# A change to a kernel

A Trainium2 kernel in Tile. Each change is traced through the code before it is run; then its result is given, and at the end why.

## The inputs

From the reference program:

~~~python
D_MODEL = 2048
BATCH = 1
SEQ = 256
DEPTH = 1
CHUNK = 64
Q_BLOCK = 128
PLE_DIM = 256
NORM_EPS = 1e-6
RW_HEADS = 16
RW_HEAD_DIM = 64
RW_WIDTH = RW_HEADS * RW_HEAD_DIM
RW_DECAY_LORA = 64
RW_A_LORA = 64
RW_GATE_LORA = 160
RW_GN_EPS = 64e-5
RW_COLS = 3 * RW_WIDTH + RW_DECAY_LORA + RW_A_LORA + RW_GATE_LORA
RW_SPLITS = (RW_WIDTH, 2 * RW_WIDTH, 3 * RW_WIDTH, 3 * RW_WIDTH + RW_DECAY_LORA, 3 * RW_WIDTH + RW_DECAY_LORA + RW_A_LORA)
MLA_HEADS = 8
MLA_Q_RANK = 512
MLA_KV_RANK = 512
MLA_NOPE = 128
MLA_ROPE = 64
MLA_V = 128
MLA_COLS = MLA_Q_RANK + MLA_KV_RANK + MLA_ROPE
ROPE_BASE = 10000.0
GATE_COLS = 2 * D_MODEL
IN_COLS = RW_COLS + MLA_COLS + GATE_COLS
D_FF = 5632
CONV_W = 3
kernel_name = 'hybrid_rwkv7_mla_convffn_block'
~~~

The reference program's inputs, by name, type and shape:

~~~text
x: float32 [1, 256, 2048]
p: float32 [1, 1, 256, 256]
positions: int32 [1, 256]
pre_mix_norm: float32 [1, 2048]
w_in: float32 [1, 2048, 8544]
rw_mu: float32 [1, 3360]
rw_w0: float32 [1, 1024]
rw_w2: float32 [1, 64, 1024]
rw_a0: float32 [1, 1024]
rw_a2: float32 [1, 64, 1024]
rw_g2: float32 [1, 160, 1024]
rw_k_k: float32 [1, 1024]
rw_k_a: float32 [1, 1024]
rw_r_k: float32 [1, 16, 64]
rw_lnx_w: float32 [1, 1024]
rw_lnx_b: float32 [1, 1024]
mla_q_norm: float32 [1, 512]
mla_w_q_up: float32 [1, 512, 1536]
mla_kv_norm: float32 [1, 512]
mla_w_kv_up: float32 [1, 512, 2048]
w_branch_rw: float32 [1, 1024, 2048]
w_branch_mla: float32 [1, 1024, 2048]
w_out: float32 [1, 2048, 2048]
post_mix_norm: float32 [1, 2048]
pre_ffn_norm: float32 [1, 2048]
w_up: float32 [1, 2048, 11264]
conv_w: float32 [1, 3, 11264]
conv_b: float32 [1, 11264]
w_down: float32 [1, 5632, 2048]
post_ffn_norm: float32 [1, 2048]
w_ple: float32 [1, 256, 2048]
w_ple_gate: float32 [1, 2048, 2048]
ple_norm: float32 [1, 2048]
~~~

## The kernel

This version passes the check below. Parts that the changes do not touch are left out, as marked.

~~~python
from contextlib import ExitStack, nullcontext
from itertools import chain
import numpy as np
import concourse.bass as bass
import concourse.tile as tile
from concourse import mybir
F32 = mybir.dt.float32
F32R = mybir.dt.float32r
I32 = mybir.dt.int32
AF = mybir.ActivationFunctionType
ALU = mybir.AluOpType
AX = mybir.AxisListType
PSUM = bass.MemoryType.PSUM
P = 128
T = 256
D = 2048
KB = D // P
C = 64
NCH = T // C
NPAIR = 8
NFF = 44
WC = 1024
NH = 8
DS = float(np.exp(-0.5))
STEP, CHUNK, SUB = 2.4, 2.8, 1.56
NONE, READY, FREE, HOLD, AHEAD, TAIL = 0, 2, 3, 5, 6, 7
INV_FREQ = [1.0, 0.7498942017555237, 0.5623413324356079, 0.4216965138912201, 0.3162277638912201, 0.23713737726211548,
            0.17782793939113617, 0.1333521455526352, 0.10000000149011612, 0.0749894231557846, 0.05623413249850273,
            0.04216964915394783, 0.03162277489900589, 0.023713737726211548, 0.017782794311642647, 0.013335213996469975,
            0.009999999776482582, 0.007498942315578461, 0.005623413249850273, 0.0042169648222625256,
            0.003162277629598975, 0.0023713738191872835, 0.0017782794311642647, 0.0013335214462131262,
            0.0010000000474974513, 0.0007498941849917173, 0.000562341301701963, 0.0004216965171508491,
            0.0003162277571391314, 0.00023713737027719617, 0.00017782794020604342, 0.0001333521504420787]
_VEC = [("g_pre", 16), ("g_ffn", 16), ("mu", 27), ("w0", 8), ("a0", 8), ("k_k", 8), ("k_a", 8), ("r_k", 8),
        ("lnx_w", 8), ("lnx_b", 8), ("q_norm", 4), ("kv_norm", 4), ("cw0", 88), ("cw1", 88), ("cw2", 88), ("cb", 88)]
VO, _n = {}, 0
for _k, _w in _VEC:
    VO[_k] = _n
    _n += _w
NV = _n
_CST = [("ident", 128), ("bones", 128), ("gmask", 128), ("lm", 32), ("m16", 4), ("m32", 2), ("i16", 16),
        ("smask", 256), ("hsel", 2)]
_CSM = [("ones", 2), ("amask", 384), ("freq", 1)]
# ... lines 44 to 51 left out
NM = _n
def _consts():
    c, mc = np.zeros((128, NC_), np.float32), np.zeros((128, NM), np.float32)
    def put(k, a):
        d, o = (c, CO) if k in CO else (mc, MO)
        d[:, o[k]:o[k] + a.shape[1]] = a
    i = np.arange(128)
# ... lines 59 to 75 left out
    put("freq", np.tile(np.array(INV_FREQ, np.float32), 4)[:, None])
    return c, mc
_TWO_PI = 2.0 * np.pi
def _bits(v, n):
    m, e = np.frexp(v)
    return float(np.ldexp(np.floor(m * 2 ** n), e - n))
# ... lines 82 to 85 left out
MAGIC = 12582912.0
PIMAX = 3.1415925
def hybrid_block(tc, A):
# ... lines 89 to 95 left out
    cp = es.enter_context(tc.tile_pool(name="cp", bufs=1))
    cst = cp.tile([P, NC_], F32, name="cst")
    vec = cp.tile([P, NV], F32, name="vec")
    def V(k, i=0, n=1):
        return vec[:, VO[k] + i:VO[k] + i + n]
    def K(k, i=0, n=128):
        return cst[:, CO[k] + i:CO[k] + i + n]
    st = cp.tile([P, 64], F32, name="st")
    sp = es.enter_context(tc.tile_pool(name="sp", bufs=4))
    wp = es.enter_context(tc.tile_pool(name="wp", bufs=2))
    nch = [0]
    def wchunk(ap, k, keep=None):
        nch[0] += 1
        h, l = [], []
        with tc.high_priority(None if nch[0] > 8 else 0):
            raw = wp.tile([P, WC], F32, name="raw", bufs=3)
            nc.sync.dma_start(raw[:], ap)
            for c in range(0, WC, 512):
                if keep is None:
                    hi = wp.tile([P, 512], F32R, name="hi", bufs=5)
                    lo = wp.tile([P, 512], F32R, name="lo", bufs=5)
                else:
                    hi, lo = keep(c // 512)
                nc.scalar.copy(hi[:], raw[:, c:c + 512])
# ... lines 120 to 122 left out
        def cols(s):
            def at(i, c, n):
                c += i * (WC // k)
                return s[c // 512][:, c % 512:c % 512 + n]
            return at
        return cols(h), cols(l)
    def split(hi, lo, src):
        act(hi, src, AF.Copy)
        tt(out=lo, in0=src, in1=hi.bitcast(F32), op=ALU.subtract)
    def fm(ps, parts, cols, first, last):
        for x, (hi, lo, mov) in enumerate(parts):
            for i in range(len(mov)):
                for c, col in enumerate(cols):
                    mm(ps[:, c, :], hi(i, col, P), mov[i][2], start=first and x == 0 and i == 0, stop=False)
        for x, (hi, lo, mov) in enumerate(parts):
            for i in range(len(mov)):
                for c, col in enumerate(cols):
                    mm(ps[:, c, 0:T], lo(i, col, P), mov[i][0], start=False,
                       stop=last and x == len(parts) - 1 and i == len(mov) - 1)
    def fm3(ps, hi, lo, cols, mov, first, last):
        n, m = len(mov), len(cols)
        for i in range(n):
            for c, col in enumerate(cols):
                f, l = first and c == 0 and i == 0, last and c == m - 1 and i == n - 1
                mm(ps[:, c, :], hi(i, col, P), mov[i][:, 0:T], start=f, stop=False)
                mm(ps[:, c, :], hi(i, col, P), mov[i][:, T:2 * T], start=False, stop=False)
                mm(ps[:, c, :], lo(i, col, P), mov[i][:, 0:T], start=False, stop=l)
            yield 1
    def tm(ps, hi, lo, sta, first, last, tok=(0, 1)):
        n = len(sta)
        for i in range(n):
            f, l = first and i == 0, last and i == n - 1
            for t in tok:
                h, x = sta[i][:, t * P:t * P + P], sta[i][:, T + t * P:T + t * P + P]
                for g, b in enumerate(ps[t]):
                    mm(b[:], h, hi(i, g * 512, 512), start=f, stop=False)
                for g, b in enumerate(ps[t]):
                    mm(b[:], h, lo(i, g * 512, 512), start=False, stop=False)
                for g, b in enumerate(ps[t]):
                    mm(b[:], x, hi(i, g * 512, 512), start=False, stop=l)
    RA, RB = 1.681914091, 0.703952253
    def rsqrt(dst, v, w):
        t, p = w
        ts(out=dst.bitcast(I32), in0=v.bitcast(I32), scalar1=-0.5, scalar2=float(0x5F1FFFF9), op0=ALU.mult, op1=ALU.add)
        if dst.shape[1] == 1:
            ts(out=t, in0=dst, scalar1=dst, scalar2=v, op0=ALU.mult, op1=ALU.mult)
        else:
            tt(out=t, in0=dst, in1=dst, op=ALU.mult)
            tt(out=t, in0=t, in1=v, op=ALU.mult)
        stt(out=dst, in0=t, scalar=-RA / RB, in1=dst, op0=ALU.add, op1=ALU.mult)
        if dst.shape[1] == 1:
            ts(out=t, in0=dst, scalar1=dst, scalar2=v, op0=ALU.mult, op1=ALU.mult)
        else:
            tt(out=t, in0=dst, in1=dst, op=ALU.mult)
            tt(out=t, in0=t, in1=v, op=ALU.mult)
        ts(out=p, in0=t, scalar1=-0.375 * RB ** 5, scalar2=1.25 * RB ** 3, op0=ALU.mult, op1=ALU.add)
        tt(out=p, in0=p, in1=t, op=ALU.mult)
        stt(out=dst, in0=p, scalar=-1.875 * RB, in1=dst, op0=ALU.add, op1=ALU.mult)
    def rstd_col(dst, ss, n):
        v = sp.tile([P, 6], F32, name="rv")
        w = dst.shape[1]
        ts(out=v[:, 0:w], in0=ss, scalar1=1.0 / n, scalar2=1e-6, op0=ALU.mult, op1=ALU.add)
        rsqrt(dst, v[:, 0:w], (v[:, 2:2 + w], v[:, 4:4 + w]))
    def to_fm(ptile, dst, rows, gain, kbs):
        for k in range(kbs[0], kbs[1], 2):
            ps = ptile("tr")
            for kb in (k, k + 1):
                o = ps[:, (kb - k) * T:(kb - k) * T + T]
                for t in range(2):
                    nc.tensor.transpose(o[:, t * P:t * P + P], rows[:, t, kb * P:kb * P + P], ident)
                if gain is not None:
                    g = V(gain, kb)
                    a = act(dst[kb][0], o, AF.Copy, scale=g)
                    v = stt(out=dst[kb][1], in0=o, scalar=g, in1=dst[kb][0].bitcast(F32),
                            op0=ALU.mult, op1=ALU.subtract)
            if gain is None:
                o = ps[:].rearrange("p (k t) -> p k t", k=2)
                hi, lo = (two(dst[k][x], dst[k + 1][x]) for x in range(2))
# ... lines 201 to 205 left out
    big = es.enter_context(tc.tile_pool(name="big", bufs=1))
    def act_tile(nm, o=0):
        t = big.tile([P, KB * 2 * T + 128], F32R, name=nm, tag="act")
        return [(t[:, x:x + T], t[:, x + T:x + 2 * T], t[:, x:x + 2 * T]) for x in range(o, o + KB * 2 * T, 2 * T)]
    def two(a, b):
        return bass.AP(a.tensor, a.offset, [a.ap[0], [b.offset - a.offset, 2], a.ap[1]])
    def row_tile(nm, s, shape=None, dt=F32):
        return big.tile(shape or [P, 2, D], dt, name=nm, tag=f"row{s}")
    def y_tile(nm):
        return row_tile(nm, 1, [P, 16 * T + 128], F32R)[:, 8:8 + 16 * T].rearrange("p (b t) -> p b t", b=8)
    uT = act_tile("uT", 8)
    psd = esp.enter_context(tc.tile_pool(name="psd", bufs=4, space=PSUM))
    pss = esp.enter_context(tc.tile_pool(name="pss", bufs=2, space=PSUM))
    nsm = [0]
    def small(nm, par=None):
        if par is None:
            par = nsm[0] % 2
            nsm[0] += 1
        return pss.tile([P, 512], F32, name=nm, tag=f"s{par}")
    xT = row_tile("xT", 0, [P, KB, T])
    def x_load(eng, kb, n):
        eng.dma_start(xT[:, kb:kb + n, :], A["xT"][kb // 4].rearrange("p (k t) -> p k t", k=4)[:, kb % 4:kb % 4 + n, :])
    def x_split(kb):
        g = V("g_pre", kb)
        act(uT[kb][0], xT[:, kb, :], AF.Copy, scale=g)
        stt(out=uT[kb][1], in0=xT[:, kb, :], scalar=g, in1=uT[kb][0].bitcast(F32),
            op0=ALU.mult, op1=ALU.subtract)
    def x_part(q):
        x_load(nc.sync, 4 * q, 4)
        for kb in range(4 * q, 4 * q + 4):
            x_split(kb)
    xn = row_tile("xn", 1)
    xr = A["x"].rearrange("(t p) d -> p t d", p=P)
    def stat_part(i):
        t, c = i // 2, slice(i % 2 * 1024, i % 2 * 1024 + 1024)
        x = xn[:, t, c]
        nc.sync.dma_start(x, xr[:, t, c])
        act(x, x, AF.Square, accum_out=st[:, i:i + 1])
    umov = [b[2] for b in uT]
    es_z = ExitStack()
    zp = es_z.enter_context(tc.tile_pool(name="zp", bufs=2, side="right"))
    es_e = ExitStack()
    mp = es_e.enter_context(tc.tile_pool(name="mp", bufs=1))
    mp.tile([P, 8], F32, name="off")
    def e1(nm, shape=None, dt=F32):
        return mp.tile(shape or [P, T], dt, name=nm, tag="e1", bufs=5)
    def e2(nm, shape=None, dt=F32):
        return mp.tile(shape or [P, 2 * T], dt, name=nm, tag="e2", bufs=17)
    def dense(mov, chunks, kc, ahead=None, cols=(0, P)):
        ps = psd.tile([P, 2, T], F32, name="d")
        n = len(chunks)
        for q, ap in enumerate(chunks):
            if ahead is not None:
                ahead(q)
            hi, lo = early.pop() if early else wchunk(ap, kc)
            yield from fm3(ps, hi, lo, cols, mov[kc * q:kc * q + kc], q == 0, q == n - 1)
        return ps
    def win_duo(i, ahead=None):
        return dense(umov, [A["w_in"][i, q] for q in range(4)], 4, ahead)
    def run(g):
        while True:
            try:
                next(g)
            except StopIteration as e:
                return e.value
    def weave(chains, work, units):
        due = 0.0
        while chains:
            chains = [g for g in chains if next(g, None) is not None]
            due += units
            while due >= 1.0:
                due -= 1.0
                next(work, None)
    def evac(out, ps, **k):
        with tc.high_priority():
            act(out, ps, AF.Copy, **k)
    def rw_mix(ps, i, dst, nb=2):
        with tc.high_priority():
            for c in range(nb):
                act(dst[:, c, :], ps[:, c, :], AF.Copy, scale=omu[:, i + c:i + c + 1])
                stt(out=dst[:, c, 1:T], in0=ps[:, c, 0:T - 1], scalar=V("mu", i + c), in1=dst[:, c, 1:T],
                    op0=ALU.mult, op1=ALU.add)
    def scaled(out, ps, nb=2):
        evac(out, ps)
        tt(out=out, in0=out, in1=rsb[:].unsqueeze(1).to_broadcast([P, nb, T]), op=ALU.mult)
    def bcast(col, dst):
        rb = e1("rb", [P, 2, P])
        for t in range(2):
            act(rb[:, t, :], col[:, t:t + 1].to_broadcast([P, P]), AF.Copy)
        rs = small("rs")
        for t in range(2):
            nc.tensor.transpose(rs[:, t * P:t * P + P], rb[:, t, :], ident)
        if dst is None:
            return rs[:, 0:T]
        act(dst, rs[:, 0:T], AF.Copy)
    def latent(duos):
        z = [e2("lat", [P, 2, T]) for h in range(2)]
        pq = small("ssq")
        for h in range(2):
# ... lines 305 to 307 left out
            for t in range(2):
                for c in range(2):
                    f = h == 0 and t == 0 and c == 0
                    mm(pq[:, 2 * t:2 * t + 2], sq[:, c, t * P:t * P + P], KM("ones", 2), start=f,
                       stop=h == 1 and t == 1 and c == 1)
        return z, pq
    def latent_norm(z, pq, gain):
        s2 = sp.tile([P, 2], F32, name="s2")
        ss = sp.tile([P, 2], F32, name="ss")
# ... lines 317 to 332 left out
    for _ in range(9):
        mm(pw[:, 0:P], warm[:, 0:P], warm[:, 0:P], start=True, stop=True)
    raw = wp.tile([P, WC], F32, name="raw", bufs=3)
# ... lines 336 to 345 left out
    for c in range(2):
        x_split(c)
        hi = wp.tile([P, 512], F32R, name="hi", bufs=5)
        lo = wp.tile([P, 512], F32R, name="lo", bufs=5)
# ... lines 350 to 355 left out
    cm = mp.tile([P, NM], F32, name="cm")
    def KM(k, n=128, i=0):
        return cm[:, MO[k] + i:MO[k] + i + n]
    def first(q):
        if q:
            x_part(q)
    pos_i = e1("pos_i", dt=I32)
    def second(q):
        if q == 0:
            nc.sync.dma_start(cst[:, 0:P], A["cst"][:, 0:P])
        elif q == 1:
            nc.sync.dma_start(pos_i[:], A["positions"].partition_broadcast(P))
        elif q == 3:
            stat_part(0)
    def third(q):
        if q == 0:
            nc.sync.dma_start(cm[:], A["cm"])
        elif q % 2:
            stat_part(1 + q // 2)
    def fourth(q):
        if q == 0:
            nc.sync.dma_start(vec[:, KB:], A["vec"][:, KB:])
        elif q == 1:
            stat_part(3)
        elif q == 2:
            nc.sync.dma_start(cst[:, P:NC_], A["cst"][:, P:NC_])
    def by_turns(gens, n):
        out = {}
        while len(out) < len(gens):
            for g in gens:
                for _ in range(n):
                    if g not in out:
                        try:
                            next(g)
                        except StopIteration as e:
                            out[g] = e.value
        return [out[g] for g in gens]
# ... lines 393 to 396 left out
    cosT = mp.tile([P, T], F32, name="cosT")
    sinT = mp.tile([P, T], F32, name="sinT")
# ... lines 399 to 401 left out
    def reduce_by(dst, src, period, shift):
        nt = e1("nt")
        ts(out=nt[:], in0=src, scalar1=1.0 / (_TWO_PI * period), scalar2=shift, op0=ALU.mult, op1=ALU.add)
        ts(out=nt[:], in0=nt[:], scalar1=MAGIC, scalar2=None, op0=ALU.add)
        ts(out=nt[:], in0=nt[:], scalar1=MAGIC, scalar2=None, op0=ALU.subtract)
        for i, c in enumerate((PI1, PI2, PI3, PI4)):
            stt(out=dst, in0=nt[:], scalar=-c * period, in1=src if i == 0 else dst, op0=ALU.mult, op1=ALU.add)
    reduce_by(ang[:], ang[:], 16384.0, 0.0)
    red = e1("red")
# ... lines 411 to 418 left out
    hw0 = cp.tile([P, 8], F32, name="hw0")
    ha0 = cp.tile([P, 8], F32, name="ha0")
    oka = cp.tile([P, 8], F32, name="oka")
# ... lines 422 to 424 left out
    omu = cp.tile([P, 27], F32, name="omu")
# ... lines 426 to 431 left out
    LM = zp.tile([P, 7, T], F32R, name="LM", bufs=1)
    akv = latent(lat[2:4])
    ps = run(dense(umov, [A["w_in1"][q] for q in range(2)], 8, cols=(0,)))
    rsb = mp.tile([P, T], F32, name="rsb")
# ... lines 436 to 448 left out
    zz = [[zp.tile([P, 2, T], F32, name="z0")], [], [], []]
# ... lines 450 to 464 left out
    Q = [slice(32 * i, 32 * i + 32) for i in range(4)]
    for i in (0, 2):
        ts(out=sinT[Q[i]], in0=sinT[Q[i]], scalar1=-1.0, scalar2=None, op0=ALU.mult)
    kpe = [mp.tile([P, T], F32, name=f"kpe{i}") for i in range(2)]
# ... lines 469 to 478 left out
    def up2(ap, lat):
        ps = yield from dense(lat, [ap], 4)
        o = e2("upo", [P, 2, T])
        evac(o[:], ps[:])
        return o
    def u_part(q):
        for kb in range(4 * q, 4 * q + 4):
            stt(out=xT[:, kb, :], in0=xT[:, kb, :], scalar=V("g_pre", kb), in1=rsb[:], op0=ALU.mult, op1=ALU.mult)
        for kb in range(4 * q, 4 * q + 4, 2):
            split(*(two(uT[kb][x], uT[kb + 1][x]) for x in range(2)), xT[:, kb:kb + 2, :])
    qp = []
    for j in range(2):
# ... lines 491 to 495 left out
        a = mp.tile([P, 2, T], F32, name=f"qp{j}")
# ... lines 497 to 501 left out
    for g in range(2):
        pv = [[psd.tile([P, 512], F32, name=f"dv{t}", tag="d")] for t in range(2)]
# ... lines 504 to 510 left out
    SC = float(192.0 ** -0.5)
    mix = row_tile("mix", 0, [P, KB, T])
    ymla = y_tile("ymla")
    def attention(h, q, k):
        pr = []
        for qi in range(2):
            n = P * (qi + 1)
            ps = small("sc")
            mm(ps[:, 0:n], q[:, qi * P:qi * P + P], k[:, 0:n], start=True, stop=False)
            mm(ps[:, 0:n], qp[h // 2][:, qi * P:qi * P + P], kpe[h % 2][:, 0:n], start=False, stop=True)
            yield 1
            s = e1("s")
            stt(out=s[:, 0:n], in0=ps[:, 0:n], scalar=SC, in1=KM("amask", n, P * qi), op0=ALU.mult, op1=ALU.add)
            m = mp.tile([P, 4], F32, name="m", bufs=4)
# ... lines 525 to 542 left out
        v1 = vt[2 + h // 4][:, (h % 4) * P:(h % 4) * P + P]
        mm(po[:, 0:T], v0, pT[:, 0:T], start=True, stop=False)
        mm(po[:, P:T], v1, pT[:, T:T + P], start=False, stop=True)
        split(ymla[:, h, 0:T], ymla[:, h, T:2 * T], po[:, 0:T])
    def rw_in(q, zz, blocks=range(3)):
        for b in blocks:
            ps = yield from win_duo(5 + 3 * q + b)
            z = zp.tile([P, 2, T], F32, name=f"z{b}")
            rw_mix(ps, 3 + 8 * b + 2 * q, z[:])
            zz.append(z)
    rw0 = chain(rw_in(0, zz[0], (1, 2)), rw_in(1, zz[1], (0,)))
    qk = []
    def qk_up(g):
        q = yield from up2(A["w_q"][g], cq)
        k = yield from up2(A["w_kv"][g], ckv)
        qk.append((q, k))
    run(qk_up(0))
    for g in range(4):
        def work(g=g):
            if g < 3:
                yield from qk_up(g + 1)
            for _ in range(12):
                next(rw0, None)
                yield 1
# ... lines 567 to 571 left out
    def branch_mla(j):
        pb = yield from dense(ym, [A["w_bm"][j, q] for q in range(2)], 4)
        evac(mix[:, 2 * j:2 * j + 2, :], pb[:], scale=0.5)
# ... lines 575 to 577 left out
    ep = es_e.enter_context(tc.tile_pool(name="ep", bufs=1))
    Xbs, krs = [[ep.tile([P, NCH, 2, C], F32, name=f"{nm}{i}") for i in range(2)] for nm in ("Xb", "kb")]
    for n in Xbs + krs:
        nc.gpsimd.memset(n[:], 0.0)
    rp16 = ep.tile([P, 16, 2 * NCH * 16], F32, name="rp16")
    nc.gpsimd.memset(rp16[:, 15, :], 1.0)
    def bc(ap, n):
        return ap.unsqueeze(1).to_broadcast([P, n, P])
    def rw_pair(J, j, k, r, v):
        par = j % 2
        def e1(nm, shape=None, dt=F32):
            return ep.tile(shape or [P, T], dt, name=nm, tag=f"e1{par}", bufs=7)
        def e2(nm, shape=None, dt=F32):
            return ep.tile(shape or [P, 2 * T], dt, name=nm, tag=f"e2{par}", bufs=3)
        def small(nm):
            return pss.tile([P, 512], F32, name=nm, tag=f"s{par}")
        c4 = lambda ap: ap.rearrange("p (c n) -> p c n", c=NCH)
        heads = ((0, slice(0, 64)), (1, slice(64, 128)))
        lwr = ep.tile([P, 4, P], F32, name="lwr", tag="lwr", bufs=2)
        nc.scalar.dma_start(lwr[:], A["w_lora"][j].rearrange("p (a n) -> p a n", a=4))
        yield NONE, STEP
        lws = ep.tile([P, 2, P], F32R, name="lws", tag="lws", bufs=2)
# ... lines 600 to 605 left out
        for x, o in enumerate((pw, pa)):
            mm(o, lws[:, x, :], LM[:, x, :], start=x == 0, stop=False)
            mm(o, lws[:, x, :], LM[:, 2 + 4 * x, :], start=False, stop=x == 1)
        yield NONE, STEP
        cs = e1("cs")
# ... lines 611 to 619 left out
        pp = ep.tile([P, NCH, C + 1], F32, name=f"pp{par}", bufs=2)
# ... lines 621 to 625 left out
        kk = e1("kk")
        act(kk[:], k, AF.Copy, scale=V("k_k", j))
        yield NONE, STEP
        sq = e1("sq1")
        act(sq[:], kk[:], AF.Square)
        yield NONE, STEP
        pq = small("pq")
        for t in range(2):
            mm(pq[:, 2 * t:2 * t + 2], sq[:, t * P:t * P + P], K("hsel", 0, 2), start=t == 0, stop=t == 1)
        yield NONE, STEP
        if par == 0:
            J["nv"] = sp.tile([P, 4, 2, 4], F32, name="nv")
        nv = J["nv"]
        ts(out=nv[:, 0, par, :], in0=pq[:, 0:4], scalar1=1e-24, scalar2=None, op0=ALU.max)
        if par == 1:
            nvs = [nv[:, i].rearrange("p r n -> p (r n)") for i in range(4)]
            rsqrt(nvs[1], nvs[0], nvs[2:])
        yield NONE, STEP
        rb = e1("rb", [P, 4, C])
        act(rb[:], nv[:, 1, par, :].unsqueeze(2).to_broadcast([P, 4, C]), AF.Copy)
        yield NONE, STEP
        nr = small("nr")
        for t in range(2):
# ... lines 649 to 651 left out
        yield NONE, STEP
        yield HOLD, STEP
        bk = ep.tile([P, NCH, 3 * C], F32, name=f"bk{par}", bufs=1)
        kr = ep.tile([P, NCH, P], F32, name=f"kr{par}", bufs=1)
# ... lines 656 to 670 left out
        for _ in range(3):
# ... lines 672 to 675 left out
        tt(out=bo[:], in0=v, in1=pr[:, 0:T], op=ALU.mult)
        yield READY, STEP
        gm = ep.tile([P, NCH, 2, 2, C], F32, name=f"gm{par}", bufs=1)
        n = ep.tile([P, NCH, C], F32, name=f"n{par}", bufs=1)
# ... lines 680 to 702 left out
        if par == 0:
            J["dg"] = ep.tile([P, 2, NCH, 16], F32, name="dg", tag="dg", bufs=1)
            J["xc"] = ep.tile([P, 2, NCH, 16], F32, name="xc", bufs=1)
        dg, xc = J["dg"], J["xc"]
# ... lines 707 to 716 left out
                for i in range(o, o + 3):
                    nc.vector.stream_shuffle(out=rp16[:, i, :], in_=dg[:].rearrange("p r c j -> p (r c j)"),
                                             mask=[i] * 16 + [16 + i] * 16)
            yield NONE, SUB
        for t in range(1, 16):
            if par == 1:
                pd = ep.tile([P, 2 * NCH, 16], F32, name="pd", tag="dg", bufs=1)
                r8 = rp16[:].rearrange("p i (q j) -> p q i j", j=16)
                tt(out=pd[:, :, 0:t + 1], in0=x8[:, :, 0:t + 1], in1=r8[:, :, 0:t + 1, t], op=ALU.mult)
                nc.vector.tensor_reduce(out=x8[:, :, t], in_=pd[:, :, 0:t + 1], axis=AX.X, op=ALU.add)
            yield NONE, SUB
        lgs = ep.tile([P, 3, P], F32R, name="lgs", bufs=2)
        act(lgs[:, 0:2, :], lwr[:, 2:4, :], AF.Copy)
        tt(out=lgs[:, 2, :], in0=lwr[:, 2, :], in1=lgs[:, 0, :].bitcast(F32), op=ALU.subtract)
        tt(out=lgs[32:64, 1, :], in0=lwr[32:64, 3, :], in1=lgs[32:64, 1, :].bitcast(F32), op=ALU.subtract)
        xc = xc[:, par]
        Xc = ep.tile([P, NCH, 32], F32, name=f"Xc{par}", bufs=1)
        tt(out=Xc[:].rearrange("p c (b j) -> p c b j", j=16), in0=xc.unsqueeze(2).to_broadcast([P, NCH, 2, 16]),
           in1=K("m32", 0, 2).unsqueeze(1).unsqueeze(3).to_broadcast([P, NCH, 2, 16]), op=ALU.mult)
        yield NONE, STEP
        cc = lambda p: p[:, 0:T].rearrange("p (c n) -> p c n", c=NCH)
        Q = [slice(32 * i, 32 * i + 32) for i in range(4)]
        def each(nm, tiles, lhsT, rhs):
            ps = small(nm)
            for c in range(NCH):
                for i, o in tiles:
                    mm(ps[Q[o], 32 * c:32 * c + 32], lhsT(i, c), rhs[Q[i], c, :], start=True, stop=True)
            return ps[:, 0:P].rearrange("p (c n) -> p c n", c=NCH)
        YH = e1("YH")
        Y, H = [YH[:, P * i:P * i + P].rearrange("p (c n) -> p c n", c=NCH) for i in range(2)]
        own = [(i, i) for i in range(4)]
        nc.vector.transpose(out=Y, in_=Xc[:])
        yield AHEAD, STEP
        ph = each("ph", own, lambda i, c: n[Q[i], c, i % 2 * 32:i % 2 * 32 + 32], Y)
        with tc.high_priority():
# ... lines 752 to 770 left out
        for h in range(2):
# ... lines 772 to 775 left out
            o = pb[:, 0:T].rearrange("p (c n) -> p c n", c=NCH)
            act(bt[:, :, h, :], o, AF.Copy) if h == 0 else nc.vector.tensor_copy(bt[:, :, h, :], o)
        yield FREE, STEP
        sv = e2("sv", [P, NCH, 2, C])
        av = e2("av", [P, NCH, 2, C])
        pv = small("pv")
        two = lambda ap: ap.rearrange("p h n -> p (h n)")
        for c in range(NCH):
            nc.tensor.transpose(pv[:, c * P:c * P + P], two(vw[:, c]), ident)
        with tc.high_priority():
            act(sv[:].rearrange("p c h n -> p (c h n)"), pv[:], AF.Copy)
        nc.gpsimd.tensor_copy(av[:], sv[:])
        R = ep.tile([P, C], F32, name=f"R{par}", bufs=1)
        lo_, hi_ = slice(0, 64), slice(64, 128)
        yield NONE, STEP
        for c in range(NCH):
            yield NONE, CHUNK
            pc = small("pc")
            b = lambda i: pc[:, i * P:i * P + P]
            o = lambda i, h, hs: pc[hs, i * P + h * C:i * P + h * C + C]
            mm(b(0), two(gm[:, c, 0]), two(sv[:, c]), start=True, stop=True)
            act(R[lo_, :], o(0, 0, lo_), AF.Copy)
            act(R[hi_, :], o(0, 1, hi_), AF.Copy)
            yield NONE, CHUNK
            mm(pc[:, P:P + C], two(Xb[:, c]), R[:], start=True, stop=True)
            act(av[lo_, c, 0, :], o(1, 0, lo_), AF.Copy, scale=-1.0)
            act(av[hi_, c, 1, :], o(1, 0, hi_), AF.Copy, scale=-1.0)
            if c < NCH - 1:
                pC = pp[:, c, C:C + 1]
                s0 = ep.tile([P, 2, C], F32, name=f"s0{par}", bufs=1)
                act(two(s0[:]), two(sv[:, c]), AF.Copy, scale=pC)
            yield NONE, CHUNK
            if c < NCH - 1:
                mm(b(2), two(bt[:, c]), two(av[:, c]), start=True, stop=True)
                for h, hs in heads:
                    stt(out=sv[hs, c + 1, h, :], in0=o(2, h, hs), scalar=pC[hs], in1=s0[hs, h, :],
                        op0=ALU.mult, op1=ALU.add)
        y = e1("y", [P, NCH, C])
        py = small("yc")
        for c in range(NCH):
            for lt, rt in ((kb[:, c], sv), (gm[:, c, 1], av))[c == 0:]:
                for h, hs in heads:
                    mm(py[hs, c * C:c * C + C], lt[:, h, :], rt[:, c, h, :], start=rt is sv or c == 0, stop=rt is av)
        act(y[:], cc(py), AF.Copy)
        yield TAIL, STEP
        if par == 0:
            J["gs"] = sp.tile([P, 5, 2, NCH], F32, name="gs")
        gs = J["gs"][:, :, par]
        bc4 = lambda ap: ap.unsqueeze(2).to_broadcast([P, NCH, C])
        nc.vector.tensor_reduce(out=gs[:, 0, :], in_=y[:], axis=AX.X, op=ALU.add)
        ts(out=gs[:, 0, :], in0=gs[:, 0, :], scalar1=1.0 / C, scalar2=None, op0=ALU.mult)
        tt(out=y[:], in0=y[:], in1=bc4(gs[:, 0, :]), op=ALU.subtract)
        yield NONE, STEP
        sq = e1("sq1", [P, NCH, C])
        act(sq[:], y[:], AF.Square)
        nc.vector.tensor_reduce(out=gs[:, 1, :], in_=sq[:], axis=AX.X, op=ALU.add)
        ts(out=gs[:, 1, :], in0=gs[:, 1, :], scalar1=1.0 / C, scalar2=64e-5, op0=ALU.mult, op1=ALU.add)
        yield NONE, STEP
        if par == 1:
            g8 = [J["gs"][:, i].rearrange("p r n -> p (r n)") for i in range(5)]
            rsqrt(g8[2], g8[1], g8[3:])
        for _ in range(3):
            yield NONE, STEP
        tt(out=y[:], in0=y[:], in1=bc4(gs[:, 2, :]), op=ALU.mult)
        yield NONE, STEP
        yield NONE, STEP
        pm = small("pm")
        for c in range(NCH):
            for hs in (lo_, hi_):
                mm(pm[hs, c * C:c * C + C], y[hs, c, :], ident[hs, hs], start=c == 0, stop=c == NCH - 1)
        y = e1("yf")
        act(y[:], pm[:, 0:T], AF.Identity, scale=V("lnx_w", j), bias=V("lnx_b", j))
        yield NONE, STEP
        tt(out=y[:], in0=y[:], in1=bo[:], op=ALU.add)
        yield NONE, STEP
        pg = small("pgt")
        mm(pg[:, 0:T], lgs[:, 0, :], LM[:, 3, :], start=True, stop=False)
        mm(pg[:, 0:T], lgs[:, 0, :], LM[:, 4, :], start=False, stop=False)
        mm(pg[:, 0:T], lgs[:, 2, :], LM[:, 3, :], start=False, stop=False)
        mm(pg[:, 0:T], lgs[0:96, 1, :], LM[0:96, 5, :], start=False, stop=True)
        tt(out=y[:], in0=y[:], in1=pg[:, 0:T], op=ALU.mult)
        split(yrw[:, j, 0:T], yrw[:, j, T:2 * T], y[:])
    def gate(i, tag="zt"):
        g = zp.tile([P, 2, T], F32, name="g", tag=tag)
        ps = yield from win_duo(i)
        with tc.high_priority():
            act(g[:], ps[:], AF.Tanh, scale=0.5)
        return g
    def gate_mla(j):
        g = yield from gate(25 + j)
        m = mix[:, 2 * j:2 * j + 2, :]
        stt(out=m, in0=g[:], scalar=1.0, in1=m, op0=ALU.add, op1=ALU.mult)
    grw = []
    TAGS = ["z0", "z1", "z2"] * 2 + ["zt"] * 2
# ... lines 870 to 882 left out
            g = yield from gate(17 + j, TAGS[j])
            act(g[:], g[:], AF.Copy, scale=0.5, bias=0.5)
            grw.append(g)
    work = dense_work()
    def duo(q):
        while len(zz[q]) < 3:
            next(work)
        J = {}
        return [rw_pair(J, 2 * q + c, *[z[:, c, :] for z in zz[q]]) for c in range(2)]
    due = 0.0
    cur, nxt, old, mark, free, q = duo(0), [], [], 0, False, 0
    while cur or old:
        if old:
            m = [next(g, None) for g in old][0]
            if m is None:
                old = []
        if cur:
            m = [next(g, None) for g in cur][0]
            if m[0] == AHEAD and q < 3:
                q += 1
                nxt, mark = duo(q), 0
            free = free or m[0] == FREE
            if m[0] == TAIL:
                assert not old
                old, cur = cur, []
        if nxt and mark != READY and (mark != HOLD or free):
            mark = [next(g, None) for g in nxt][0][0]
        if nxt and mark == READY and not cur:
            cur, nxt, free = nxt, [], False
        due += m[1] if m else STEP
        while due >= 1.0:
            due -= 1.0
            next(work, None)
    run(work)
    es_e.close()
    es_t = ExitStack()
    pe = es_t.enter_context(tc.tile_pool(name="pe", bufs=1))
    e = pe.tile([P, 2, D], F32, name="e")
    pS = pe.tile([P, 2, 2 * T], F32R, name="pS")
    pf = e[:, 0, 0:2 * T].rearrange("p (k t) -> p k t", k=2)
# ... lines 923 to 925 left out
    gtp = es_m.enter_context(tc.tile_pool(name="gtp", bufs=2))
    mixs = es_m.enter_context(tc.tile_pool(name="mxp", bufs=1)).tile([P, KB, 2 * T], F32R, name="mixs")
    yr = [yrw[:, b, :] for b in range(8)]
    for j in range(8):
# ... lines 930 to 932 left out
        t3 = gtp.tile([P, 2, T], F32, name="g3")
        with tc.high_priority():
            tt(out=t3[:], in0=g[:], in1=pb[:], op=ALU.mult)
        (tt if j >= 6 else nc.gpsimd.tensor_tensor)(out=t3[:], in0=t3[:], in1=mix[:, d, :], op=ALU.add)
        def mixed(t3=t3, d=d):
            split(mixs[:, d, 0:T], mixs[:, d, T:2 * T], t3[:])
# ... lines 939 to 943 left out
    def queued(ins):
        return nullcontext() if ins is None else tc.issue_after(ins.ins)
    def tm_all(pool, w, stat, done, late=0, keep=None, side=(), after=None):
        side = list(side)
        n = w.shape[0] // 2
        q = 0
        for gs, kc in (((0, 1), 1), ((2,), 2), ((3,), 2)):
            ps = [[pool.tile([P, 512], F32, name=f"e{t}" if g == 2 else f"o{t}{g % 3}") for g in gs] for t in range(2)]
            held = []
            for k in range(0, n, kc):
                own = gs == (3,) and k >= n - late
                if side:
                    side.pop(0)()
                with queued(after[q] if after and q < 2 else None):
                    hi, lo = wchunk(w[q], kc, (lambda c, k=k: keep(k - n + late + c)) if own and keep else None)
                q += 1
                a = (ps, hi, lo, [stat(k + c) for c in range(kc)], k == 0, k + kc == n)
                tm(*a, (0,) if own else (0, 1))
                if own:
                    held.append(a)
            for t in range(2):
                if t == 1:
                    for a in held:
                        tm(*a, (1,))
                for g, b in zip(gs, ps[t]):
                    done(t, g, b)
    def load(dst, src):
        return lambda: nc.sync.dma_start(dst, src)
    def gain_bc(pool, ap, name="gbc"):
        g = pool.tile([P, D], F32, name=name)
        return g, [load(g[:, c:c + 1024], ap[c:c + 1024].partition_broadcast(P)) for c in range(0, D, 1024)]
    def col4(c0):
        return st[:, c0:c0 + 8].rearrange("p (t g) -> p t g", t=2)
    def post(gb, mg, gbc, c0):
        late = []
        def done(t, g, b):
            junk = gb.tile([P, 512], F32, name="junk", bufs=2)
            cs_ = slice(g * 512, g * 512 + 512)
            with tc.high_priority():
                act(junk[:], b[:], AF.Square, accum_out=col4(c0)[:, t, g:g + 1])
                def gained():
                    tt(out=mg[:, t, cs_], in0=b[:], in1=gbc[:, cs_], op=ALU.mult)
                if g < 3:
                    gained()
                else:
                    late.append(gained)
                if len(late) == 2:
# ... lines 991 to 994 left out
    def rstd4(r, c0):
        nc.vector.tensor_reduce(out=r, in_=col4(c0), axis=AX.X, op=ALU.add)
        rstd_col(r, r, D)
    def post_rows(h, mg, c0, dst, gain):
        r = st[:, c0 + 8:c0 + 10]
        for g in range(4):
            cs_ = slice(g * 512, g * 512 + 512)
            for t in range(2):
                i = stt(out=h[:, t, cs_], in0=mg[:, t, cs_], scalar=r[:, t:t + 1], in1=h[:, t, cs_], op0=ALU.mult, op1=ALU.add)
                if g == 0:
                    rows = i
            a, v = to_fm(lambda nm: trp.tile([P, 512], F32, name=nm), dst, h, gain, (4 * g, 4 * g + 4))
            if g == 0:
                order = [rows, v]
        return order + [a]
    trp = es_t.enter_context(tc.tile_pool(name="trp", bufs=2, space=PSUM))
    def embed(pool, gs):
        for g in gs:
            hi, lo = wchunk(A["w_ple"][g], 2)
            ps = [[pool.tile([P, 512], F32, name=f"e{t}")] for t in range(2)]
            tm(ps, hi, lo, [pS[:, 0, :], pS[:, 1, :]], True, True)
            for t in range(2):
                act(e[:, t, g * 512:g * 512 + 512], ps[t][0][:], AF.Copy, scale=0.5)
# ... lines 1018 to 1022 left out
    with tc.tile_pool(name="gb", bufs=1) as gb, tc.tile_pool(name="pso", bufs=1, space=PSUM, reuse_waits="tile") as pso:
        gbc, gl = gain_bc(gb, A["g_pm"])
        for t in range(2):
            pso.tile([P, 512], F32, name=f"e{t}")
# ... lines 1027 to 1031 left out
    fp = es_f.enter_context(tc.tile_pool(name="fp", bufs=1))
    f = fp.tile([P, NFF, T], F32, name="f")
    es_g = ExitStack()
    es_g.enter_context(tc.tile_pool(name="pad", bufs=1, side="right")).tile([P, 72], F32, name="pad")
    fsp = es_g.enter_context(tc.tile_pool(name="fs", bufs=4, side="right"))
    gb = es_g.enter_context(tc.tile_pool(name="gb2", bufs=1, side="right"))
    with tc.tile_pool(name="fw", bufs=2) as fw, tc.tile_pool(name="psu", bufs=3, space=PSUM, reuse_waits="tile") as psu:
        u2m = u2
        zc = [fp.tile([P, 2, T + 2], F32, name=f"zc{i}") for i in range(2)]
        for z in zc:
            nc.gpsimd.memset(z[:, :, 0:2], 0.0)
        def conv_sum(j, ps):
            z = zc[j % 2]
            y = fw.tile([P, 2, T], F32, name="cy")
            with tc.high_priority():
                act(y[:], ps[:, :, 0:T], AF.Copy)
                tt(out=z[:, :, 2:T + 2], in0=ps[:, :, T:2 * T], in1=y[:], op=ALU.add)
        def conv(j):
            z = zc[j % 2]
            y = fw.tile([P, 2, T], F32, name="cy")
            tt(out=z[:, :, 2:T + 2], in0=z[:, :, 2:T + 2], in1=u2s[:].unsqueeze(1).to_broadcast([P, 2, T]), op=ALU.mult)
            for c in range(2):
                m = j + NFF * c
                act(y[:, c, :], z[:, c, 2:T + 2], AF.Identity, bias=V("cb", m), scale=V("cw2", m))
                stt(out=y[:, c, :], in0=z[:, c, 1:T + 1], scalar=V("cw1", m), in1=y[:, c, :], op0=ALU.mult, op1=ALU.add)
                stt(out=y[:, c, :], in0=z[:, c, 0:T], scalar=V("cw0", m), in1=y[:, c, :], op0=ALU.mult, op1=ALU.add)
            act(y[:, 0, :], y[:, 0, :], AF.Gelu_apprx_tanh)
            tt(out=f[:, j, :], in0=y[:, 0, :], in1=y[:, 1, :], op=ALU.mult)
        highs = row_tile("highs", 1, [P, 16 * T + 128], F32R)[:, 8:8 + 16 * T].rearrange("p (b n) -> p b n", b=8)
        pu, parts = {}, []
        for n, (j, q) in enumerate([(j, q) for q in range(4) for j in range(3)] + [(j, q) for j in range(3, NFF) for q in range(4)]):
            if q == 0:
                pu[j] = psu.tile([P, 2, 512], F32, name="d")
            ps = pu[j]
            with queued(rows[n] if n < 2 else None):
                keep = None if j < 3 else lambda c: (highs[:, 2 * q + c, :],
                                                     wp.tile([P, 512], F32R, name=("hi", "lo")[c], bufs=5))
                parts.append((*wchunk(A["w_up"][j, q], 4, keep), u2m[4 * q:4 * q + 4]))
            if j < 3 or q == 3:
                fm(ps, parts, [0, P], j > 2 or q == 0, q == 3)
                parts = []
            if j < 2 and q == 3:
                conv_sum(j, ps)
            if (j, q) == (0, 3):
                with queued(rows[2]):
                    for t in range(2):
                        for g in range(4):
                            junk = gb.tile([P, 512], F32, name="junk", bufs=2)
# ... lines 1080 to 1082 left out
            if (j, q) == (3, 0):
                rbr = fp.tile([P, 2, P], F32, name="rbr")
                for t in range(2):
                    act(rbr[:, t, :], r[:, t:t + 1].to_broadcast([P, P]), AF.Copy)
                prb = trp.tile([P, 512], F32, name="tr")
                for t in range(2):
                    nc.tensor.transpose(prb[:, t * P:t * P + P], rbr[:, t, :], ident)
                u2s = fp.tile([P, T], F32, name="u2s")
# ... lines 1091 to 1094 left out
                conv(2)
            if j > 2 and q == 3:
                conv_sum(j, ps)
                conv(j)
    mg = row_tile("mg2", 1)
    h2 = act_tile("h2T")
    with tc.tile_pool(name="psw", bufs=1, space=PSUM, reuse_waits="tile") as psw:
        gbc, gl = gain_bc(gb, A["g_pf"])
        gple, gl2 = gain_bc(gb, A["g_pl"], "gple")
        def f_split(kb):
            s = fsp.tile([P, 2 * T], F32R, name="fsplit")
            split(s[:, 0:T], s[:, T:2 * T], f[:, kb, :])
            return s
# ... lines 1108 to 1111 left out
        def gated(t, g, b):
            cs_ = slice(g * 512, g * 512 + 512)
            x = e[:, t, cs_]
            end = g == 3 and t == 1
            if g == 3 and t == 0:
                tt(out=eg[:], in0=e[:, 1, cs_], in1=gple[:, cs_], op=ALU.mult)
            th = gb.tile([P, 512], F32, name="th", tag="junk", bufs=2)
            junk = gb.tile([P, 512], F32, name="junk", bufs=2)
            with tc.high_priority():
# ... lines 1121 to 1123 left out
                if end:
                    stt(out=eg[:], in0=th[:], scalar=1.0, in1=eg[:], op0=ALU.add, op1=ALU.mult)
                else:
                    tt(out=x, in0=x, in1=gple[:, cs_], op=ALU.mult)
                if g == 3:
                    finish(t)
        def finish(t):
            r = st[:, 46 + t:47 + t]
            nc.vector.tensor_reduce(out=r, in_=col4(38)[:, t, :], axis=AX.X, op=ALU.add)
            rstd_col(r, r, D)
            for a in range(0, D, 512):
                q = nc.scalar if a % 1024 else nc.sync
                n = 512
                o, x = h[:, t, a:a + n], eg[:] if t == 1 and a == D - n else e[:, t, a:a + n]
                stt(out=o, in0=x, scalar=r, in1=o, op0=ALU.mult, op1=ALU.add)
                q.dma_start(orow[:, t, a:a + n], o)
        es_f.close()
        es_f = ExitStack()
        lp = es_f.enter_context(tc.tile_pool(name="late", bufs=1, reuse_waits="tile"))
        late = lp.tile([P, 10, 2, 512], F32R, name="late")
        eg = lp.tile([P, 512], F32, name="eg")
# ... lines 1145 to 1150 left out
def _layout(I):
    A = {}
# ... lines 1153 to 1155 left out
    A["pT"] = np.ascontiguousarray(f("p")[0].T)
    A["positions"] = np.ascontiguousarray(np.asarray(I["positions"])[0].astype(np.int32, copy=False))
    A["cst"], A["cm"] = _consts()
    i = np.arange(P)
    vec = np.zeros((P, NV), np.float32)
    def cols(k, a):
        a = np.asarray(a).reshape(-1, P).T
        vec[:, VO[k]:VO[k] + a.shape[1]] = a
# ... lines 1164 to 1176 left out
    def stat(w, blocks, kc):
        kb = w.shape[0] // P
        out = np.empty((len(blocks), kb // kc, P, kc, 2, P), np.float32)
        wr = w.reshape(kb // kc, kc, P, w.shape[1])
        for i, b in enumerate(blocks):
            for c in range(2):
                out[i, :, :, :, c, :] = wr[:, :, :, b[c]:b[c] + P].transpose(0, 2, 1, 3)
        return out.reshape(len(blocks), kb // kc, P, kc * 2 * P)
# ... lines 1185 to 1198 left out
    for j in range(8):
        c = slice(j * P, j * P + P)
        wl[j, :, 0], wl[j, :, 1] = np.tile(w2[:, c], (2, 1)), np.tile(a2[:, c], (2, 1))
        wl[j, :, 2], wl[j, 0:96, 3] = g2[0:128, c], np.tile(g2[128:160, c], (3, 1))
# ... lines 1203 to 1214 left out
    def mov(w):
        r = w.reshape(-1, P, D)
        q = w.reshape(-1, 2, P, D)
        return np.concatenate([r[:, :, 0:1024]] + [q[:, :, :, c:c + 512].transpose(0, 2, 1, 3).reshape(-1, P, 1024)
                                                  for c in (1024, 1536)], 0)
# ... lines 1220 to 1224 left out
def kernel(**inputs):
    import concourse.bacc as bacc
    from concourse.bass_utils import run_bass_kernel_spmd
    arrays = _layout(inputs)
    nc = bacc.Bacc("TRN2", target_bir_lowering=False, num_devices=1)
    A = {k: nc.dram_tensor(f"in_{k}", a.shape, mybir.dt.from_np(a.dtype), kind="ExternalInput").ap()
         for k, a in arrays.items()}
    A["out"] = nc.dram_tensor("out_0", (T, D), F32, kind="ExternalOutput").ap()
    with tile.TileContext(nc) as tc:
        hybrid_block(tc, A)
    r = run_bass_kernel_spmd(nc, [{f"in_{k}": a for k, a in arrays.items()}], core_ids=[0])
    return r.results[0]["out_0"].reshape(1, T, D)
~~~

## The check

Each version is built for the chip and then run in the instruction-level simulator with its race detector on. The run must end, and the outputs must be finite and agree with the reference within bounds. A version can fail by a data race, a semaphore race, a deadlock, NaN or inf, wrong values, a read of memory that it has not written, or a refusal by the build. The simulator fills memory that was never written with NaN and refuses most reads of bytes that still belong to an earlier tile. Tile gives a tile its slot at its first write; tiles of one tag take their slots in the order in which the code first writes them, while other ready work may be reordered; a deadlock over slots is found when the kernel is built.

## Change 1, to the kernel above

~~~diff
--- before.py
+++ after.py
@@ -23,7 +23,7 @@
 NH = 8
 DS = float(np.exp(-0.5))
 STEP, CHUNK, SUB = 2.4, 2.8, 1.56
-NONE, READY, FREE, HOLD, AHEAD, TAIL = 0, 2, 3, 5, 6, 7
+NONE, READY, FREE, HOLD, AHEAD, TAIL, CHUNKS, REST = 0, 2, 3, 5, 6, 7, 8, 9
 INV_FREQ = [1.0, 0.7498942017555237, 0.5623413324356079, 0.4216965138912201, 0.3162277638912201, 0.23713737726211548,
             0.17782793939113617, 0.1333521455526352, 0.10000000149011612, 0.0749894231557846, 0.05623413249850273,
             0.04216964915394783, 0.03162277489900589, 0.023713737726211548, 0.017782794311642647, 0.013335213996469975,
@@ -834,8 +834,9 @@
         if par == 1:
             g8 = [J["gs"][:, i].rearrange("p r n -> p (r n)") for i in range(5)]
             rsqrt(g8[2], g8[1], g8[3:])
-        for _ in range(3):
-            yield NONE, STEP
+        yield NONE, STEP
+        yield NONE, STEP
+        yield REST, STEP
         tt(out=y[:], in0=y[:], in1=bc4(gs[:, 2, :]), op=ALU.mult)
         yield NONE, STEP
         yield NONE, STEP
@@ -891,13 +892,16 @@
         return [rw_pair(J, 2 * q + c, *[z[:, c, :] for z in zz[q]]) for c in range(2)]
     due = 0.0
     cur, nxt, old, mark, free, q = duo(0), [], [], 0, False, 0
+    rest = chunks = False
     while cur or old:
-        if old:
+        if old and not (rest and cur and not chunks):
             m = [next(g, None) for g in old][0]
+            rest = m is not None and m[0] == REST
             if m is None:
                 old = []
         if cur:
             m = [next(g, None) for g in cur][0]
+            chunks = chunks or m[0] == AHEAD
             if m[0] == AHEAD and q < 3:
                 q += 1
                 nxt, mark = duo(q), 0
@@ -908,7 +912,7 @@
         if nxt and mark != READY and (mark != HOLD or free):
             mark = [next(g, None) for g in nxt][0][0]
         if nxt and mark == READY and not cur:
-            cur, nxt, free = nxt, [], False
+            cur, nxt, free, chunks = nxt, [], False, False
         due += m[1] if m else STEP
         while due >= 1.0:
             due -= 1.0
~~~

### Trace

1. The hunks in order.
 - Hunk 1 adds two marker constants, `CHUNKS` = 8 and `REST` = 9. It touches no buffer.
 - Hunk 2 turns the third of three empty yields after the group-norm `rsqrt` into `yield REST, STEP`. The number of yields stays three.
 - Hunk 3 adds `rest` and `chunks`. The old pair is stepped only if `not (rest and cur and not chunks)`, and `chunks` becomes true when `cur` yields `AHEAD`.
 - Hunk 4 clears `chunks` when `nxt` becomes `cur`.
 Hunks 3 and 4 change the order in which the code writes tiles of the tags `e10`/`e11` (7 slots each) and `s0`/`s1` (2 slots each), also against the writes of `lgs` (2 slots, both parities) and `lwr` (2 slots, both parities).

2. Control flow. Is `m` always set, and does the loop end? When `old` is paused the guard requires `cur`, so `m = [next(g, None) for g in cur][0]` sets it. `cur` always passes `AHEAD` before `TAIL`, so `chunks` becomes true. In the last trip `cur` is empty and the guard lets `old` run on. `assert not old` at `TAIL`: after `AHEAD` the old pair needs five more resumes, while `cur` still has twelve `CHUNK` yields and more. The Python loop closes cleanly. `CHUNKS` is never yielded and is harmless.

3. First handoff by hand. Pair 0 yields `TAIL`, so `old` = pair 0. Pair 1 is at `READY` and becomes `cur`, with `chunks` = False. The next iterations resume pair 0:
 - resume 1: sum and mean subtraction;
 - resume 2: square and variance;
 - resume 3: `rsqrt` in parity 1;
 - resume 4: empty;
 - resume 5: yields `REST`, so `rest` = True.
 Pair 1 meanwhile has made only a few steps from `READY`. Before its `AHEAD` it must pass at least the fifteen yields of `for t in range(1, 16)`. So the pause really takes place, and lasts until pair 1 has yielded `AHEAD`.

4. What does pair 0 still own while paused? After `REST` it still has to run `tt(out=y[:] ...)`, the `pm` transposing matmuls, `y = e1("yf")`, the add of `bo`, and the `pg` matmuls, which read `lgs[:, 0, :]`, `lgs[:, 2, :]` and `lgs[0:96, 1, :]`. Both parities of pair 0 hold an `lgs` tile. The allocation is `ep.tile([P, 3, P], F32R, name="lgs", bufs=2)`, with no parity in the name. Both slots of that tag are therefore occupied by pair 0.

5. What does pair 1 write before `AHEAD`? After the fifteen `SUB` yields it runs `lgs = ep.tile(...)` and `act(lgs[:, 0:2, :], lwr[:, 2:4, :], AF.Copy)` for both parities. These need the two slots of pair 0. In the former order the tail of pair 0 took ten resumes after `TAIL`, and ended before pair 1 finished its fifteen `SUB` yields. Now the `pg` matmuls of pair 0 come later in the code than pair 1's `lgs` writes.

6. Is that alone a deadlock? Not necessarily. Other ready work may be reordered, so pair 0's `pg` could be scheduled first if nothing before it depends on pair 1's `lgs`. Pair 1's `YH` transpose reads `Xc`, which does not read `lgs`. The question becomes whether something ordered ahead of `pg` through another tag waits for pair 1's `lgs`.

7. The iteration in which pair 1 yields `AHEAD` (call it A). `q` is 0, so `q` becomes 1, hence a correction to any count by pairs: `nxt` at the first handoff was itself created at pair 0's `AHEAD`, which made `q` = 1. At pair 1's `AHEAD` `q` goes 1 to 2 and `nxt = duo(2)`. The same iteration steps `nxt` once: both parities allocate `lwr = ep.tile([P, 4, P], F32, name="lwr", tag="lwr", bufs=2)` and issue `nc.scalar.dma_start(lwr[:], ...)`. Pair 1 holds both `lwr` slots, and its last reads are the `lgs` copies and subtractions of step 5. So pair 2's `lwr` DMA waits for pair 1's `lgs` instructions.

8. Old against `nxt` after A. `old` is stepped first in each iteration.
 - A+1: pair 0 scales `y`; pair 2 makes its second step, starting with `lws`.
 - A+2: pair 0 is empty; pair 2 makes its third step.
 - A+3: pair 0 writes `pm` (tag `s0`/`s1`) and `yf`; pair 2 makes its fourth step.
 - A+4: pair 0 adds `bo`; pair 2 makes its fifth step.
 - A+5: pair 0 allocates `pg = small("pgt")` and issues the `pg` matmuls.
 Before A+5, pair 2 has made five steps. The matmuls `mm(o, lws[:, x, :], LM[:, x, :], ...)` are in its step 2 plus the number of yields in the six omitted lines. Up to three such yields still put them before `pgt`.

9. Which tag does the destination of those matmuls have? The lines that define `pw, pa` are among the omitted ones, as is the `lws` conversion. A matmul must write to PSUM, and the helper that every printed PSUM tile in `rw_pair` uses is `small`, tag `s{par}`. With that tag, pair 2's `pw` tile must be first written before pair 0's `pgt` of the same parity. Its first write reads `lws`, whose only printed source for pair 2 is its `lwr` (`w_lora[j]`).

10. Following the cycle for one parity:
 - pair 1's `act(lgs...)` needs an `lgs` slot, released only after pair 0's `pg` matmuls;
 - pair 0's `pg` matmuls write `pgt`, which comes after pair 2's `pw` in tag `s{par}`;
 - pair 2's `pw` matmuls need `lws`, which needs the `lwr` DMA;
 - that DMA needs an `lwr` slot, released only after pair 1's `lgs` reads of `lwr`.
 This returns to the start. No reordering of ready work opens it, since each link is a slot release, a first-write order within a tag, or a data dependency. The finding is a slot deadlock at pair 1's `lgs`, whichever order the rest is scheduled in.

11. Remaining places. `gs` and `nv` are in `sp` with 4 slots; one `gs` per pair is pending, so they close. Pair 0's `y` and `bo` stay live in `e1{par}` longer, next to pair 1's tiles, among 7 slots; the total depends on omitted lines, and no fault can be formed from it. No new operand, engine or address appears, and values would be unchanged had the schedule existed. Tile adds the semaphores, so no race follows from the new order.

12. Weighing. The control flow is sound and the arithmetic unchanged. The pause carries pair 0's `lgs` reads past pair 1's `lgs` writes and past pair 2's `lwr` and `pw`, with two slots each for `lgs` and `lwr`. The forecast is a deadlock over slots found at the build. One reliance is that omitted lines place `pw`/`pa` in a `small` tile.

Verdict before the run: it deadlocks (chance of passing: 6 in 100).

### Result

The version deadlocked.

~~~text
DeadlockException: Deadlock detected!
Tile lgs_4983 (needed by I-4984, InstActivation from kernel.py::729) is waiting for a slot of tag 'lgs' (without tag= or offset=, a tile's tag is its name) of pool 'ep' (bufs=2); all of that tag's slots are held by lgs_3553, lgs_3559.
Tile lwr_5027 (needed by I-5028, InstDMACopy from kernel.py::597) is waiting for a slot of tag 'lwr' (without tag= or offset=, a tile's tag is its name) of pool 'ep' (bufs=2); all of that tag's slots are held by lwr_3581, lwr_3583.
Tile h_9524 (needed by I-9720, InstDMACopy from kernel.py::975) is waiting for a slot of tag 'row0' of pool 'big' (bufs=1); all of that tag's slots are held by mix_1509.
Tile pp0_6826 (needed by I-6827, InstMemset from kernel.py::621) is waiting for a slot of tag 'pp0' (without tag= or offset=, a tile's tag is its name) of pool 'ep' (bufs=2); all of that tag's slots are held by pp0_3879, pp0_5364.
Tile pp1_6831 (needed by I-6832, InstMemset from kernel.py::621) is waiting for a slot of tag 'pp1' (without tag= or offset=, a tile's tag is its name) of pool 'ep' (bufs=2); all of that tag's slots are held by pp1_3884, pp1_5369.
Tile xc_7542 (needed by I-7580, InstActivation from kernel.py::712) is waiting for a slot of tag 'xc' (without tag= or offset=, a tile's tag is its name) of pool 'ep' (bufs=1); all of that tag's slots are held by xc_6080.
Tile g_7118 (needed by I-7328, InstActivation from kernel.py::863) is waiting for a slot of tag 'z0' of pool 'zp' (bufs=2); all of that tag's slots are held by z0_3267, z0_4443.
Tile g_7330 (needed by I-7597, InstActivation from kernel.py::863) is waiting for a slot of tag 'z1' of pool 'zp' (bufs=2); all of that tag's slots are held by z1_3442, z1_4686.
Tile g_7599 (needed by I-7770, InstActivation from kernel.py::863) is waiting for a slot of tag 'z2' of pool 'zp' (bufs=2); all of that tag's slots are held by z2_3663, z2_4861.
[cut]
~~~

## Trying a fix

Step 10 found the cycle. lgs_4983 at line 729 is pair 1's tile; its two slots are held by pair 0's lgs_3553 and lgs_3559. lwr_5027 at line 597 is pair 2's, waiting on pair 1's lwr_3581 and lwr_3583. The list is cut.

~~~diff
--- before.py
+++ after.py
@@ -837,4 +837,10 @@
         yield NONE, STEP
         yield NONE, STEP
+        pg = small("pgt")
+        mm(pg[:, 0:T], lgs[:, 0, :], LM[:, 3, :], start=True, stop=False)
+        mm(pg[:, 0:T], lgs[:, 0, :], LM[:, 4, :], start=False, stop=False)
+        mm(pg[:, 0:T], lgs[:, 2, :], LM[:, 3, :], start=False, stop=False)
+        mm(pg[:, 0:T], lgs[0:96, 1, :], LM[0:96, 5, :], start=False, stop=True)
+        split(yrw[:, j, 0:T], yrw[:, j, T:2 * T], pg[:, 0:T])
         yield REST, STEP
         tt(out=y[:], in0=y[:], in1=bc4(gs[:, 2, :]), op=ALU.mult)
@@ -850,10 +856,6 @@
         tt(out=y[:], in0=y[:], in1=bo[:], op=ALU.add)
         yield NONE, STEP
-        pg = small("pgt")
-        mm(pg[:, 0:T], lgs[:, 0, :], LM[:, 3, :], start=True, stop=False)
-        mm(pg[:, 0:T], lgs[:, 0, :], LM[:, 4, :], start=False, stop=False)
-        mm(pg[:, 0:T], lgs[:, 2, :], LM[:, 3, :], start=False, stop=False)
-        mm(pg[:, 0:T], lgs[0:96, 1, :], LM[0:96, 5, :], start=False, stop=True)
-        tt(out=y[:], in0=y[:], in1=pg[:, 0:T], op=ALU.mult)
+        tt(out=bo[:], in0=yrw[:, j, 0:T].bitcast(F32), in1=yrw[:, j, T:2 * T].bitcast(F32), op=ALU.add)
+        tt(out=y[:], in0=y[:], in1=bo[:], op=ALU.mult)
         split(yrw[:, j, 0:T], yrw[:, j, T:2 * T], y[:])
     def gate(i, tag="zt"):
~~~

Pair 0's last lgs reads now precede REST, so both slots free before pair 1's lgs writes, and its lwr slots follow. The gate waits as two halves in its own yrw block, overwritten only at the end, so no tile or byte is added; bo takes their sum after its last read. The risk is e1: pair 0's y and bo stay live beside pairs 1 and 2 in seven slots, a count resting on omitted lines, as does yrw's earlier first write. Chance of passing: 66 in 100.

The patched version passed the check.

The pass confirms that the ring opens once the `pg` matmuls precede `REST`; it does not show which shared tag closed it. The patch cures the fault and keeps the pause, but gives up holding back the gate matmuls, and adds a split and a sum. More slots for `lgs` would be another place. The e1 and `yrw` risks rested on left-out lines, and the patched version was not run on a chip.

## Why change 1 failed

The deciding rule is the check's slot rule together with the code's `bufs=2`: a tile gets its slot at its first write, and a slot comes free only after the last use of the tile that holds it. Before the change the tail took ten resumes from the handoff, so it ended before pair 1 got through its fifteen `SUB` yields. With that order the two slots, which both parities share, were always released without waiting for a later pair's `lgs`. A later place in the code is not by itself a deadlock, as step 6 says: something ahead of the `pg` matmuls must also wait for pair 1's `lgs`.

On a chip. The build stops while the instructions are being ordered, so no program exists and nothing reaches a chip.

The trace in hindsight. The forecast of a deadlock was right. Steps 5, 7 and 10 decided it. One phrase is false: step 7's "`q` is 0, so `q` becomes 1"; at pair 1's `AHEAD` `q` is 1 and becomes 2, as the same step then states. The counts of ten resumes, twelve `CHUNK` yields and five steps of pair 2 recount correctly. Step 9 rested on left-out lines for the tag of `pw`, and step 8 on the number of hidden yields. The runs settle that a cycle through `lgs` existed, not which tag closed it. The patched version leaves `pm` and `yf` behind the pause and passed, so their place is no fault once `lgs` is free.

To carry over. When a change delays the tail of one software-pipelined stage, take each tile that the tail still reads, count the slots of its tag across all stages, and check whether the next stages write that tag, or an earlier tile of a tag the tail needs, first in the code.
